# A change to a kernel

A Trainium2 kernel in raw Bass. Each change is traced through the code before it is run; then its result is given, and at the end why.

## The inputs

From the reference program:

~~~python
D_MODEL = 1024
BATCH = 1
SEQ = 1024
DEPTH = 1
HEAD_DIM = 64
SWA_Q_HEADS = 8
SWA_KV_HEADS = 2
SWA_GROUP = SWA_Q_HEADS // SWA_KV_HEADS
WINDOW = 128
BLOCK = 128
FOX_HEADS = 8
SWA_WIDTH = SWA_Q_HEADS * HEAD_DIM
SWA_KV_WIDTH = SWA_KV_HEADS * HEAD_DIM
FOX_WIDTH = FOX_HEADS * HEAD_DIM
NUM_BUCKETS = 32
MAX_DISTANCE = 128
PEER_HEADS = 8
N_KEYS = 128
N_EXPERTS = N_KEYS * N_KEYS
PEER_TOPK = 16
PEER_QDIM = 128
PEER_HALF = PEER_QDIM // 2
PEER_CHUNK = 128
N_MOD = 6
EPS = 1e-6
NEG = -1e30
IN_SPLITS = (SWA_WIDTH, SWA_KV_WIDTH, SWA_KV_WIDTH, FOX_WIDTH, FOX_WIDTH, FOX_WIDTH, FOX_HEADS, D_MODEL, D_MODEL)
IN_WIDTH = sum(IN_SPLITS)
IN_OFFSETS = tuple(int(o) for o in np.cumsum(IN_SPLITS)[:-1])
kernel_name = "gated_swa_fox_peer_hybrid"
_drawn_inputs = setup_inputs
def setup_inputs(seed: int = 0) -> dict:
    key = jax.random.key(seed)
    ks = jax.random.split(key, 20)
    f32 = jnp.float32
    nrm = lambda k, shape, s: jax.random.normal(k, shape, f32) * s
    return {
        "x": nrm(ks[0], (BATCH, SEQ, D_MODEL), 1.0),
        "c": nrm(ks[1], (BATCH, D_MODEL), 1.0),
        "norm_mix_g": 1.0 + nrm(ks[2], (DEPTH, D_MODEL), 0.02),
        "norm_ffn_g": 1.0 + nrm(ks[3], (DEPTH, D_MODEL), 0.02),
        "w_ada": nrm(ks[4], (DEPTH, D_MODEL, N_MOD * D_MODEL), 0.5 * D_MODEL ** -0.5),
        "b_ada": nrm(ks[5], (DEPTH, N_MOD * D_MODEL), 0.02),
        "w_in": nrm(ks[6], (DEPTH, D_MODEL, IN_WIDTH), D_MODEL ** -0.5),
        "b_forget": 2.0 + nrm(ks[7], (DEPTH, FOX_HEADS), 0.5),
        "sinks": nrm(ks[8], (DEPTH, SWA_Q_HEADS), 0.5),
        "w_branch_a": nrm(ks[9], (DEPTH, SWA_WIDTH, D_MODEL), SWA_WIDTH ** -0.5),
        "w_branch_b": nrm(ks[10], (DEPTH, FOX_WIDTH, D_MODEL), FOX_WIDTH ** -0.5),
        "w_out": nrm(ks[11], (DEPTH, D_MODEL, D_MODEL), D_MODEL ** -0.5),
        "rel_bias": nrm(ks[12], (NUM_BUCKETS, SWA_Q_HEADS), 0.5),
        "w_query": nrm(ks[13], (DEPTH, D_MODEL, PEER_HEADS * PEER_QDIM), D_MODEL ** -0.5),
        "sub_keys": nrm(ks[14], (DEPTH, PEER_HEADS, 2, N_KEYS, PEER_HALF), PEER_HALF ** -0.5),
        "expert_down": nrm(ks[15], (DEPTH, N_EXPERTS, D_MODEL), D_MODEL ** -0.5),
        "expert_up": nrm(ks[16], (DEPTH, N_EXPERTS, D_MODEL), 0.3),
        "final_norm_g": 1.0 + nrm(ks[17], (D_MODEL,), 0.02),
    }
def setup_inputs(seed=0):
    import zlib
    import numpy as np
    out = dict(_drawn_inputs(seed))
    spreads = {}
    factors = {'norm_mix_g': 8.0,
     'norm_ffn_g': 7.541,
     'b_ada': 4.055,
     'b_forget': 2.716,
     'sinks': 104.297,
     'rel_bias': 3.675,
     'final_norm_g': 22.616}
    for name, (base, spread) in spreads.items():
        noise = np.random.default_rng([zlib.crc32(name.encode()), seed]).standard_normal(out[name].shape)
        drawn = base * np.exp(spread * noise) if base else spread * noise
        out[name] = __import__('jax').numpy.asarray(drawn.astype(out[name].dtype))
    for name, factor in factors.items():
        out[name] = (out[name] * factor).astype(out[name].dtype)
    return out
~~~

## The kernel

This version passes the check below. Parts that the changes do not touch are left out, as marked.

~~~python
from contextlib import ExitStack
import numpy as np
import concourse.bass as bass
from concourse import mybir
F32 = mybir.dt.float32
F32R = mybir.dt.float32r
U32 = mybir.dt.uint32
BF16 = mybir.dt.bfloat16
ALU = mybir.AluOpType
ACT = mybir.ActivationFunctionType
AX = mybir.AxisListType
P = 128
D = 1024
KT = D // P
S = 1024
TT = S // P
HALF = 512
NH = S // HALF
HD = 64
# ... lines 20 to 35 left out
SCALE = HD ** -0.5
# ... lines 37 to 53 left out
class Memory:
# ... lines 55 to 58 left out
    def at(self, name, shape, kb, dt=F32):
        return self.nc.alloc_sbuf_tensor_at(name, shape, dt, offset=SBUF_BASE + int(kb * 1024))
    def sem(self, name):
        return self.nc.alloc_semaphore(name)
    def stage(self, fn, *args):
        with self.nc.cleanup_on_exit():
            fn(self.nc, self, *args)
# ... lines 66 to 94 left out
class NormEnd:
    UNITS = NH * KT
    FULL = 4
    GRP = TT // NH
    def __init__(self, nc, m, t, name, which, rows, scaled, banks, kb):
        self.nc, self.m, self.t, self.which = nc, m, t, which
        self.rows, self.scaled, self.banks = rows, scaled, banks
# ... lines 102 to 107 left out
    def turn(self, pe, u):
# ... lines 109 to 113 left out
        for i in range(self.GRP):
            mm = self.nc.tensor.transpose(self.m.psum[:, u % self.banks, i * P:(i + 1) * P],
                                          self.rows[:, self.GRP * g + i, k * P:(k + 1) * P], self.t.ident[:])
        mm.then_inc(self.turned, 1)
    def lo(self, eng, engine, sem, u):
        g, k = divmod(u, KT)
        cols = slice(g * HALF, (g + 1) * HALF)
# ... lines 121 to 123 left out
    def scalar(self, act):
        t = self.t
        for u in range(self.UNITS):
# ... lines 127 to 130 left out
            self.nc.scalar.activation(self.full[:, u % self.FULL], self.m.psum[:, u % self.banks], ACT.Identity,
                                      bias=t.shift[:, self.which, k:k + 1], scale=t.gain[:, self.which, k:k + 1]) \
# ... lines 133 to 146 left out
def first_norm(nc, m, t, a):
# ... lines 148 to 157 left out
    rows = m.at("fn_rows", [9 * KT, P], 167)
# ... lines 159 to 174 left out
    GRP = end.GRP
    with nc.Block() as block:
        @block.sync
        def _(sp):
# ... lines 179 to 186 left out
            for src, n in ((a.c, 1), (a.b_ada, 6), (a.norm_mix_g, 1), (a.norm_ffn_g, 1)):
                sp.dma_start(rows[at:at + n * KT, :], src[0].rearrange("(k p) -> k p", p=P)).then_inc(small, 16)
# ... lines 189 to 203 left out
        def _(act):
            act.wait_ge(cturned, 1)
            nc.scalar.activation(t.cols[:], m.psum[:, 6, 0:9 * KT], ACT.Copy).then_inc(columns, 1)
# ... lines 207 to 221 left out
        def _(dve):
            def scale(g):
                c = slice(GRP * g, GRP * g + GRP)
# ... lines 225 to 235 left out
            for k in range(KT):
# ... lines 237 to 249 left out
                if k == 3 or k == 7:
                    scale(k // 4)
# ... lines 252 to 260 left out
        def _(pe):
            pe.wait_ge(small, 64)
            nc.tensor.transpose(m.psum[:, 6, 0:9 * KT], rows[:], t.ident[0:9 * KT, 0:9 * KT]).then_inc(cturned, 1)
# ... lines 264 to 277 left out
        mm = nc.tensor.matmul(out, l_lo(k), r_hi(k), start=False, stop=k == steps - 1)
    return mm
def projections(nc, m, t, a):
# ... lines 281 to 304 left out
    with nc.Block() as block:
# ... lines 306 to 325 left out
        def _(act):
            def split(g, u, n=P):
# ... lines 328 to 330 left out
                nc.scalar.activation(w_hi[:, u, :, 0:n], raw[:, u, :, 0:n], ACT.Copy).then_inc(hi, 1)
            def q_step(g, u):
                split(g + 1, 1 - u)
                act.wait_ge(done, g + 1)
                nc.scalar.activation(t.qkvT[:, g], m.psum[:, 2 * u:2 * u + 2], ACT.Copy).then_inc(out, 1)
# ... lines 336 to 378 left out
        def _(pool):
# ... lines 380 to 387 left out
            for n in range(MODS * KT):
# ... lines 389 to 394 left out
                for h in range(2):
                    cols = slice(h * PART, (h + 1) * PART)
# ... lines 397 to 414 left out
        def _(pe):
            def chunk(g, u, n=P):
# ... lines 417 to 419 left out
                for h in range(NH):
                    cols = slice(h * HALF, (h + 1) * HALF)
# ... lines 422 to 441 left out
def values(nc, m, t, a):
    fl = m.at("v_forget", [FOX_HEADS, S], 188)
    fe = m.at("v_forget_exp", [FOX_HEADS, S], 192)
    one = m.at("v_ones", [FOX_HEADS, S], 196)
# ... lines 446 to 454 left out
    copied = m.sem("v_copied")
    lined = m.sem("v_lined")
    linec = m.sem("v_line_copied")
    wrote = m.sem("v_line_written")
    bands = m.sem("v_bands")
    vchunks = [5, 14, 15, 16, 17]
    with nc.Block() as block:
        @block.sync
        def _(sp):
            sp.dma_start(pick[:], a.line_const[0:BUCKETS, :]).then_inc(small, 16)
            sp.dma_start(outside[:], a.line_const[BUCKETS:BUCKETS + 1, :].partition_broadcast(FOX_HEADS)) \
                .then_inc(small, 16)
            sp.dma_start(rel[:], a.rel_bias).then_inc(small, 16)
            for g in range(2):
                for half in range(2):
                    sp.dma_start(t.kdup[half * HD:(half + 1) * HD, g], t.qkvT[g * HD:(g + 1) * HD, 4]) \
                        .then_inc(bands, 16)
            sp.dma_start(t.negsink[:], a.sinks.partition_broadcast(P)).then_inc(bands, 16)
            sp.wait_ge(linec, 1)
            sp.dma_start(t.line_dram, line[:].unsqueeze(1).to_broadcast([FOX_HEADS, P, LINE])).then_inc(wrote, 16)
            sp.wait_ge(wrote, 16)
            for h in range(FOX_HEADS):
                src = bass.AP(t.line_dram.tensor, h * P * LINE + P - 1, [[LINE - 1, P], [1, 2 * P]])
                sp.dma_start(t.band[:, h], src).then_inc(bands, 16)
            sp.wait_ge(bands, 16 * (5 + FOX_HEADS))
        @block.tensor
        def _(pe):
            pe.wait_ge(small, 48)
            nc.tensor.matmul(m.psum[0:FOX_HEADS, 7, 0:LINE], rel[:], pick[:], start=True, stop=True) \
                .then_inc(lined, 1)
            for n, c in enumerate(vchunks):
                for q in range(2):
                    u = 2 * n + q
                    if u >= 4:
                        pe.wait_ge(copied, u - 3)
                    for i in range(4):
                        mm = nc.tensor.transpose(m.psum[:, 2 + u % 4, i * P:(i + 1) * P],
                                                 t.qkvT[:, c, (4 * q + i) * P:(4 * q + i + 1) * P], t.ident[:])
                    mm.then_inc(turned, 1)
        @block.scalar
        def _(act):
            act.wait_ge(fv, 1)
            nc.scalar.activation(fe[:], fl[:], ACT.Abs).then_inc(fx, 1)
            act.wait_ge(fx, 1)
            nc.scalar.activation(fe[:], fe[:], ACT.Exp, scale=-1.0).then_inc(fx, 1)
            act.wait_ge(fx, 2)
            nc.scalar.activation(fe[:], fe[:], ACT.Ln, bias=1.0).then_inc(fx, 1)
        @block.gpsimd
        def _(pool):
            nc.gpsimd.memset(one[:], 1.0).then_inc(fo, 1)
        @block.vector
        def _(dve):
            z = m.psum[0:FOX_HEADS, 0:2]
            nc.vector.tensor_scalar(fl[:], z, t.bfl[:, 0:1], None, ALU.add).then_inc(fv, 1)
            dve.wait_ge(lined, 1)
            dve.wait_ge(small, 48)
            nc.vector.tensor_tensor(line[:], m.psum[0:FOX_HEADS, 7, 0:LINE], outside[:], ALU.add) \
                .then_inc(linec, 1)
            dve.wait_ge(fv, 1)
            dve.wait_ge(fx, 1)
            nc.vector.tensor_scalar(fl[:], fl[:], -1.0, 0.0, ALU.mult, ALU.max).then_inc(fv, 1)
            for n in range(len(vchunks)):
                for q in range(2):
                    u = 2 * n + q
                    dve.wait_ge(turned, u + 1)
                    nc.vector.tensor_copy(t.v[:, 4 * q:4 * q + 4, n * P:(n + 1) * P],
                                          m.psum[:, 2 + u % 4].rearrange("p (i c) -> p i c", c=P)).then_inc(copied, 1)
            dve.wait_ge(fv, 2)
            dve.wait_ge(fx, 3)
            nc.vector.tensor_tensor(fe[:], fe[:], fl[:], ALU.add).then_inc(fv, 1)
            dve.wait_ge(fv, 3)
            dve.wait_ge(fo, 1)
            nc.vector.tensor_tensor_scan(t.negF[:], one[:], fe[:], 0.0, ALU.mult, ALU.add).then_inc(fv, 1)
            dve.wait_ge(bands, 16 * (5 + FOX_HEADS))
            nc.vector.tensor_scalar(t.negsink[:], t.negsink[:], -1.0, None, ALU.mult).then_inc(copied, 1)
def hold(eng, t):
    eng.sem_inc(t.passed, 1)
def attention(nc, m, t):
    JOBS = [(br, par, n) for br in (0, 1) for par in (0, 1) for n in range(TT)]
    NJ = len(JOBS)
# ... lines 535 to 541 stand in the diff
    pT = m.at("at_pT", [P, 2, S], 192)
    b_st = m.at("at_band", [P, 2, 2 * P], 200)
    mx = m.at("at_max", [P, NJ], 202)
    nm = m.at("at_negmax", [P, NJ], 202.25)
    rs = m.at("at_rowsum", [P, NJ], 202.5)
    se = m.at("at_sinkexp", [P, NJ], 202.75)
# ... lines 548 to 553 stand in the diff
    k_win = m.sem("at_staged_k_window")
    b_win = m.sem("at_staged_band")
    negf_out = m.sem("at_negF_out")
    negf_in = [m.sem(f"at_negF_in{i}") for i in range(2)]
    scored = m.sem("at_scored")
    maxed = m.sem("at_maxed")
    negated = m.sem("at_negated")
    expd = m.sem("at_exp")
    sunk = m.sem("at_sink_exp")
    turned = m.sem("at_turned")
    copied_a = m.sem("at_copied_act")
    copied_v = m.sem("at_copied_dve")
    weighted = m.sem("at_weighted")
    dens = m.sem("at_denominators")
    inv = m.sem("at_inverted")
    normed = m.sem("at_normed")
    def keys(job):
        br, par, n = job
        return list(range(0 if br == 0 else max(n - 1, 0), n + 1))
    groups = [[keys(j)[x:x + 4] for x in range(0, len(keys(j)), 4)] for j in JOBS]
    before = [sum(len(g) for g in groups[:j]) for j in range(NJ + 1)]
    NGR = before[NJ]
    assert NGR % 2 == 0 and NJ % len(scs) == 0
    NC = NGR // 2
    def after(eng, sem, count):
        at_least(eng, sem, count + 1)
    def groups_before(i, j):
        return i * NGR + before[j] if j >= 0 else (i - 1) * NGR + before[NJ + j]
    def copies(eng, copy, mine, sem, i, j):
        for x, grp in enumerate(groups[j]):
            G = before[j] + x
            if G % 2 != mine:
                continue
            after(eng, turned, i * NGR + (G + 1))
            after(eng, weighted, i * NJ + (j - 1))
            w = len(grp) * P
            copy(pT[:, j % 2, x * HALF:x * HALF + w], flat[:, (4 + G % 2) * HALF:(4 + G % 2) * HALF + w]) \
                .then_inc(sem, 1)
    def pairs(eng, body):
        with eng.Fori(0, PAIRS - 1) as i:
            body(i, False)
        body(PAIRS - 1, True)
    def run(i, last, j, *stages):
        for stage, ahead in stages:
            if j + ahead < NJ:
                stage(i, j + ahead)
            elif not last:
                stage(i + 1, j + ahead - NJ)
    with nc.Block() as block:
        @block.sync
        def _(sp):
            def load(i, par):
                h = i * 2 + par
                row = t.negf_dram[h:h + 1, :] if isinstance(h, int) else t.negf_dram[bass.ds(h, 1), :]
                sp.dma_start(nf[:, par], row.partition_broadcast(P)).then_inc(negf_in[par], 16)
            sp.dma_start(t.negf_dram, t.negF[:]).then_inc(negf_out, 16)
            sp.wait_ge(negf_out, 16)
            for par in range(2):
                load(0, par)
            with sp.Fori(0, PAIRS - 1) as i:
                for par in range(2):
                    after(sp, maxed, i * NJ + (par + 1) * TT)
# ... lines 616 to 621 stand in the diff
                hold(pool, t)
                nc.gpsimd.tensor_copy(k_st[:, 1], t.kdup[:, i // 2]).then_inc(k_win, 1)
                after(pool, maxed, i * NJ)
                hold(pool, t)
                for par in range(2):
                    nc.gpsimd.tensor_copy(b_st[:, par], t.band[:, i * 2 + par]).then_inc(b_win, 1)
                if not last:
                    after(pool, scored, i * NJ + FOX)
                    hold(pool, t)
                    nc.gpsimd.tensor_copy(k_st[:, 0], t.qkvT[:, i + 11]).then_inc(k_fox, 1)
            pairs(pool, pair)
        @block.tensor
        def _(pe):
            for sem in (scored, turned, weighted):
# ... lines 636 to 647 stand in the diff
                k0, w = ks[0] * P, len(ks) * P
                for h in range(0, w, HALF):
# ... lines 650 to 657 stand in the diff
                mm.then_inc(scored, 1)
            def turn(i, j):
                pe.wait_ge(expd, i * NJ + (j + 1))
                k0 = keys(JOBS[j])[0]
                for x, grp in enumerate(groups[j]):
                    G = before[j] + x
                    after(pe, copied_v if G % 2 else copied_a, i * NC + G // 2)
                    for y, kt in enumerate(grp):
                        o = (4 + G % 2) * HALF + y * P
                        mm = nc.tensor.transpose(flat[:, o:o + P], scs[j % 4][:, (kt - k0) * P:(kt - k0 + 1) * P],
                                                 t.ident[:])
                    mm.then_inc(turned, 1)
            def weigh(i, j):
                br, par, n = JOBS[j]
                G = before[j + 1]
                after(pe, copied_a, i * NC + (G + 1) // 2)
                after(pe, copied_v, i * NC + G // 2)
                after(pe, normed, i * NJ + max(j - 1, 0))
                ks = keys(JOBS[j])
                for y, kt in enumerate(ks):
                    col = i * P + (P + par * HD) if br == 0 else (i // 2) * HD
                    mm = nc.tensor.matmul(m.psum[:, 6 + j % 2, 0:HD], pT[:, j % 2, y * P:(y + 1) * P],
                                          t.v[:, kt, bass.ds(col, HD)], start=y == 0, stop=y == len(ks) - 1)
                mm.then_inc(weighted, 1)
            def pair(i, last):
                for j in range(NJ):
                    run(i, last, j, (score, AHEAD_S), (turn, 1), (weigh, 0))
            for j in range(AHEAD_S):
                score(0, j)
            turn(0, 0)
            pairs(pe, pair)
        @block.scalar
        def _(act):
            act.sem_inc(copied_a, 1)
            def exp(i, j):
                br, par, n = JOBS[j]
                w = len(keys(JOBS[j])) * P
                act.wait_ge(negated, i * NJ + (j + 1))
                nc.scalar.activation(scs[j % 4][:, 0:w], scs[j % 4][:, 0:w], ACT.Exp,
                                     bias=nm[:, j:j + 1], accum_out=rs[:, j:j + 1]).then_inc(expd, 1)
                if br == 1:
                    nc.scalar.activation(se[:, j:j + 1], t.negsink[:, bass.ds(i * 2 + par, 1)], ACT.Exp,
# ... lines 700 to 718 stand in the diff
            pairs(act, pair)
        @block.vector
        def _(dve):
            for sem in (maxed, copied_v, normed):
                dve.sem_inc(sem, 1)
            def maximum(i, j):
                br, par, n = JOBS[j]
                w = len(keys(JOBS[j])) * P
                if br == 0 and n == 0:
                    dve.wait_ge(negf_in[par], i * 16 + 16)
                if j == FOX:
                    dve.wait_ge(b_win, i * 2 + 2)
                after(dve, turned, groups_before(i, j - 3))
                after(dve, scored, i * NJ + (j + 1))
                hold(dve, t)
                bias = nf[:, par, 0:w] if br == 0 else b_st[:, par, 2 * P - w:2 * P]
                nc.vector.tensor_tensor_reduce(scs[j % 4][:, 0:w], flat[:, 2 * (j % 2) * HALF:][:, 0:w], bias,
                                               1.0, -3e38, ALU.add, ALU.max, mx[:, j:j + 1]).then_inc(maxed, 1)
                after(dve, maxed, i * NJ + (j + 1))
                if br == 0:
                    nc.vector.tensor_scalar(nm[:, j:j + 1], mx[:, j:j + 1], -1.0, None, ALU.mult) \
                        .then_inc(negated, 1)
                else:
                    nc.vector.tensor_scalar(nm[:, j:j + 1], mx[:, j:j + 1], -1.0,
                                            t.negsink[:, bass.ds(i * 2 + par, 1)], ALU.mult, ALU.min) \
                        .then_inc(negated, 1)
            def copy(i, j):
                copies(dve, nc.vector.tensor_copy, 1, copied_v, i, j)
            def divide(i, j):
                br, par, n = JOBS[j]
                dve.wait_ge(expd, i * NJ + (j + 1))
                den = rs
                if br == 1:
                    w = j - FOX
                    dve.wait_ge(sunk, i * NS + (w + 1))
                    nc.vector.tensor_tensor(dn[:, j:j + 1], rs[:, j:j + 1], se[:, j:j + 1], ALU.add) \
                        .then_inc(dens, 1)
                    dve.wait_ge(dens, i * NS + (w + 1))
                    den = dn
                nc.vector.reciprocal(rc[:, j:j + 1], den[:, j:j + 1]).then_inc(inv, 1)
                dve.wait_ge(inv, i * NJ + (j + 1))
                after(dve, weighted, i * NJ + (j + 1))
                nc.vector.tensor_scalar(t.o[:, 1 - br, n, bass.ds(i * P + par * HD, HD)],
                                        m.psum[:, 6 + j % 2, 0:HD], rc[:, j:j + 1], None, ALU.mult) \
                    .then_inc(normed, 1)
            def pair(i, last):
                for j in range(NJ):
                    run(i, last, j, (maximum, AHEAD_S), (copy, 1), (divide, 0))
            for j in range(AHEAD_S):
                maximum(0, j)
            copy(0, 0)
            pairs(dve, pair)
def mixing(nc, m, t, a):
    KB = 4
    oT_hi = m.at("mx_oT_hi", [P, 2 * KB, S], 52, F32R)
    oT_lo = m.at("mx_oT_lo", [P, 2 * KB, S], 84, F32R)
    raw = m.at("mx_raw", [P, 2, 2 * KB, P], 180)
    w_hi = m.at("mx_w_hi", [P, 2, 2 * KB, P], 188, F32R)
    w_lo = m.at("mx_w_lo", [P, 2, 2 * KB, P], 196, F32R)
    gate = m.at("mx_gate", [P, 2, 2, S], 20)
    part = m.at("mx_part", [P, 2, S], 36)
    mix = m.at("mx_sum", [P, 2, S], 44)
    landed = [m.sem(f"mx_w_landed{i}") for i in range(2)]
    gated = [m.sem(f"mx_gate_landed{i}") for i in range(2)]
    turned = m.sem("mx_turned")
    o_hi = m.sem("mx_o_hi")
    o_lo = m.sem("mx_o_lo")
    hi = m.sem("mx_hi")
    lo = m.sem("mx_lo")
    done = m.sem("mx_done")
    scaled = m.sem("mx_scaled")
    summed = m.sem("mx_summed")
    m_hi = m.sem("mx_m_hi")
    m_lo = m.sem("mx_m_lo")
    UNITS = 2 * KB * NH
    with nc.Block() as block:
        @block.sync
        def _(sp):
            w_a = a.w_branch_a[0].rearrange("(k p) (c n) -> c p k n", p=P, n=P)
            w_b = a.w_branch_b[0].rearrange("(k p) (c n) -> c p k n", p=P, n=P)
# ... lines 799 to 812 left out
        def _(pe):
# ... lines 814 to 822 left out
            def chunk(g, u):
# ... lines 824 to 826 left out
                for br in range(2):
                    for h in range(NH):
                        cols = slice(h * HALF, (h + 1) * HALF)
                        mm = three_pass(nc, m.psum[:, 4 * u + 2 * br + h],
                                        lambda k: w_hi[:, u, br * KB + k], lambda k: w_lo[:, u, br * KB + k],
                                        lambda k: oT_hi[:, br * KB + k, cols],
                                        lambda k: oT_lo[:, br * KB + k, cols], KB)
# ... lines 834 to 836 left out
        def _(act):
            for x in range(UNITS):
                c, h = divmod(x, NH)
                act.wait_ge(turned, x + 1)
                nc.scalar.activation(oT_hi[:, c, h * HALF:(h + 1) * HALF], m.psum[:, x % 8], ACT.Copy) \
                    .then_inc(o_hi, 1)
            def split(g, u):
# ... lines 844 to 846 left out
                nc.scalar.activation(w_hi[:, u], raw[:, u], ACT.Copy).then_inc(hi, 1)
            def step(g, u, last=False):
# ... lines 849 to 851 left out
                hold(act, t)
                nc.scalar.activation(t.mixT_hi[:, g], mix[:, u], ACT.Copy).then_inc(m_hi, 1)
# ... lines 854 to 862 left out
        def _(dve):
            for x in range(UNITS):
                c, h = divmod(x, NH)
                cols = slice(h * HALF, (h + 1) * HALF)
# ... lines 867 to 869 left out
            def step(g, u):
                dve.wait_ge(done, g + 1)
                dve.wait_ge(gated[u], (g - u) * 16 + 32)
                for br in range(2):
                    if not (isinstance(g, int) and g == 0):
                        dve.wait_ge(summed, g)
                    b = 4 * u + 2 * br
                    nc.vector.tensor_tensor(part[:, br], m.psum[:, b:b + 2].rearrange("p b n -> p (b n)"),
                                            gate[:, u, br], ALU.mult).then_inc(scaled, 1)
# ... lines 879 to 884 left out
        def _(pool):
# ... lines 886 to 889 left out
            def step(g, u, last=False):
# ... lines 891 to 893 left out
                hold(pool, t)
# ... lines 895 to 900 left out
def out_and_norm(nc, m, t, a):
    SLOTS = 4
    GRP = TT // NH
# ... lines 904 to 927 left out
    with nc.Block() as block:
        @block.sync
        def _(sp):
            for k in range(KT):
# ... lines 932 to 934 left out
                if k >= KT - NH:
                    h = k - (KT - NH)
                    rows = slice(h * GRP * P, (h + 1) * GRP * P)
                    sp.dma_start(x[:, h * GRP:(h + 1) * GRP], a.x[0, rows, :].rearrange("(i p) n -> p i n", p=P)) \
# ... lines 939 to 945 left out
        def _(act):
            for k in range(KT):
                act.wait_ge(w_landed[k % SLOTS], 16 * (k // SLOTS + 1))
                nc.scalar.activation(w_hi[:, k], raw[:, k % SLOTS], ACT.Copy).then_inc(hi, 1)
# ... lines 950 to 969 left out
        def _(pe):
            def product(b, i, h, k):
                rows = slice(i * P, (i + 1) * P)
                cols = slice(h * HALF, (h + 1) * HALF)
                out = m.psum[:, b]
                nc.tensor.matmul(out, t.mixT_hi[:, k, rows], w_hi[:, k, cols], start=k == 0, stop=False)
                nc.tensor.matmul(out, t.mixT_hi[:, k, rows], w_lo[:, k, cols], start=False, stop=False)
                return nc.tensor.matmul(out, t.mixT_lo[:, k, rows], w_hi[:, k, cols], start=False,
# ... lines 978 to 993 left out
        def _(dve):
            def scale(g):
                c = slice(GRP * g, GRP * g + GRP)
# ... lines 997 to 1006 left out
            for g in range(NH * TT):
                i, h = divmod(g, NH)
                cols = slice(h * HALF, (h + 1) * HALF)
# ... lines 1010 to 1017 left out
                if g == NH * TT - 4:
                    scale(0)
            scale(1)
# ... lines 1021 to 1033 left out
class Ahead:
    def __init__(self, nc, m, t, a, name, first, count):
# ... lines 1036 to 1041 left out
        self.out = m.at(name + "gelu", [P, 2, S], 7)
# ... lines 1043 to 1048 left out
    def load(self, sp, n, u):
        at_least(sp, self.turned, n - 1)
        e = n + self.first
        rows = slice(e * P, (e + 1) * P) if isinstance(e, int) else bass.ds(e * P, P)
        sp.dma_start(self.raw[:, u], self.a.expert_down[0, rows, :]).then_inc(self.landed[u], 16)
# ... lines 1054 to 1065 left out
    def split(self, act, n, u):
# ... lines 1067 to 1069 left out
        self.nc.scalar.activation(self.full[:], turned, ACT.Copy).then_inc(self.hi_done, 1)
        at_least(act, self.gelued, n * 2 - 2)
        self.nc.scalar.activation(self.hi[:, u].rearrange("p k n -> p (k n)"), turned, ACT.Copy) \
# ... lines 1073 to 1078 left out
    def product(self, out, u, h, k):
        cols = slice(h * HALF, (h + 1) * HALF)
        mm = self.nc.tensor.matmul
# ... lines 1082 to 1096 left out
def routing(nc, m, t, a):
# ... lines 1098 to 1101 left out
    qT = m.at("r_qT", [P, 2, S], 108)
    knat = m.at("r_keys", [P, 2 * PEER_HEADS, HD], 116)
# ... lines 1104 to 1159 left out
    with nc.Block() as block:
# ... lines 1161 to 1185 left out
        def _(pe):
# ... lines 1187 to 1194 left out
            def query(g, u, unit):
                pe.wait_ge(lo, g + 1)
                for h in range(NH):
                    at_least(pe, drained, unit + (h - 1))
                    cols = slice(h * HALF, (h + 1) * HALF)
# ... lines 1200 to 1209 left out
            def score(g, u, pair):
# ... lines 1211 to 1216 left out
                for i in (2 * pair, 2 * pair + 1):
                    for s in range(2):
                        rows = slice(s * HD, (s + 1) * HD)
                        mm = nc.tensor.matmul(score_at(i, s), qT[rows, u, i * P:(i + 1) * P], kst[rows, u],
# ... lines 1221 to 1245 left out
        def _(act):
            for q in range(2):
                act.wait_ge(kturned, q + 1)
                nc.scalar.activation(kT[:, 4 * q:4 * q + 4], m.psum[:, 2 + q].rearrange("p (h k) -> p h k", k=P),
                                     ACT.Copy).then_inc(kcopied, 1)
            def split(g, u, unit):
                act.wait_ge(landed[u], (g - u) * 8 + 16)
                at_least(act, produced, unit)
                nc.scalar.activation(w_hi[:, u], raw[:, u], ACT.Copy).then_inc(hi, 1)
            def queries(g, u, unit):
                if not (isinstance(g, int) and g < 2):
                    act.wait_ge(scored, g * PAIRS_T - PAIRS_T)
                hold(act, t)
                nc.scalar.activation(kst[:, u], kT[:, g], ACT.Copy).then_inc(kstaged, 1)
                for h in range(NH):
                    act.wait_ge(produced, unit + (h + 1))
                    nc.scalar.activation(qT[:, u, h * HALF:(h + 1) * HALF], m.psum[:, h], ACT.Copy) \
# ... lines 1263 to 1299 left out
        def _(dve):
            def held(g):
                if not isinstance(g, int):
                    hold(dve, t)
# ... lines 1304 to 1442 left out
def gate_table(nc, m, t, a):
# ... lines 1444 to 1447 left out
    GS = S // GT // STEPS
    BS = TB // GT // GS
    out = m.at("g_table", [P, 2, P, TB], 84)
    rT = m.at("g_routeT", [P, 3, S], 148)
    g_hi = m.at("g_hi", [P, S], 160, F32R)
    g_lo = m.at("g_lo", [P, S], 164, F32R)
# ... lines 1454 to 1471 left out
    with nc.Block() as block:
# ... lines 1473 to 1538 left out
        def _(pool):
            ah.rest(pool, 0, 0)
            pool.wait_ge(lo, 1)
            def step(n, u):
                for y in range(GS):
# ... lines 1544 to 1546 left out
                    if not isinstance(g, int):
                        hold(pool, t)
# ... lines 1549 to 1555 left out
        def _(act):
            ah.split(act, 0, 0)
            act.wait_ge(copied, 6)
            nc.scalar.activation(g_hi[:], rT[:, 2], ACT.Copy).then_inc(hi, 1)
            def step(n, q):
# ... lines 1561 to 1563 left out
                for y in range(GS):
# ... lines 1565 to 1567 left out
                    nc.scalar.activation(out[:, buf, :, tok:tok + GT],
                                         m.psum[:, 4 + y % 4].rearrange("p (c e) -> p e c", e=P), ACT.Copy) \
# ... lines 1570 to 1577 left out
        def _(sp):
            def step(n, q):
# ... lines 1580 to 1583 left out
                if q % BS == BS - 1:
                    sp.wait_ge(out_s, n * GS + GS)
                    tok = (n + 1) * (GS * GT) - TB
                    words = slice(tok * P, (tok + TB) * P) if isinstance(tok, int) else bass.ds(tok * P, TB * P)
# ... lines 1588 to 1593 left out
def experts(nc, m, t, a, out):
    acc = t.acc
    W_hi = m.at("e_w_hi", [P, 4, S], 116, F32R)
    W_lo = m.at("e_w_lo", [P, 4, S], 132, F32R)
# ... lines 1598 to 1603 left out
    Gc = m.at("e_table", [P, 2, S], 7)
    Wg = m.at("e_gelu", [P, S], 15)
# ... lines 1606 to 1640 left out
    GRP = TT // NH
# ... lines 1642 to 1649 left out
    with nc.Block() as block:
        @block.sync
        def _(sp):
            def rows(src, g):
# ... lines 1654 to 1656 left out
            def load_left(g, u, ahead):
# ... lines 1658 to 1661 left out
                src = plane(t.gelus, chunk(g, True)) if ahead else rows(a.expert_down, chunk(g, False))
                sp.dma_start(left[:, u], src).then_inc(l_land[u], 16)
            def load_up(g, u, ahead):
                at_least(sp, u_lo, g - 1)
                sp.dma_start(Uraw[:, u], rows(a.expert_up, chunk(g, ahead))).then_inc(u_land[u], 16)
# ... lines 1667 to 1673 left out
            def step(g, q, ahead):
# ... lines 1675 to 1677 left out
                if isinstance(g, int) and g == 0:
                    load_up(g, u, ahead)
                    for buf in range(2):
                        sp.wait_ge(t.table_stored[buf], 16 * S // TABLE_TOKENS // 2)
# ... lines 1682 to 1698 left out
        def _(pe):
# ... lines 1700 to 1705 left out
            def activations(g):
                pe.wait_ge(dt_lo, g + 1)
                for h in range(NH):
                    at_least(pe, gelu, g * 2 + (h - 1))
                    cols = slice(h * HALF, (h + 1) * HALF)
# ... lines 1711 to 1713 left out
            def up_part(g, q):
# ... lines 1715 to 1717 left out
                for j in range(8 * c, 8 * c + 8):
                    at_least(pe, acc_d, g * 8 + (j - 3 - 8 * (c + 2)))
                    rows = slice((j // 2) * P, (j // 2 + 1) * P)
                    cols = slice((j % 2) * HALF, (j % 2 + 1) * HALF)
                    three_pass(nc, m.psum[:, 4 + j % 4], lambda k: W_hi[:, pair + k, rows],
                               lambda k: W_lo[:, pair + k, rows], lambda k: U_hi[:, pair + k, cols],
# ... lines 1724 to 1736 left out
        def _(act):
            def downT(g):
                act.wait_ge(turned, g + 1)
                at_least(act, a_done, g * 2)
                nc.scalar.activation(DT_hi[:].rearrange("p k n -> p (k n)"),
                                     m.psum[:, 2:4].rearrange("p b n -> p (b n)"), ACT.Copy).then_inc(dt_hi, 1)
            def step(g, q, ahead):
# ... lines 1744 to 1754 left out
                nc.scalar.activation(W_hi[:, q], Gc[:, q % 2], ACT.Copy).then_inc(w_hi, 1)
                act.wait_ge(u_land[q % 2], (g - q % 2) * 8 + 16)
                nc.scalar.activation(U_hi[:, q], Uraw[:, q % 2], ACT.Copy).then_inc(u_hi, 1)
# ... lines 1758 to 1771 left out
        def _(dve):
# ... lines 1773 to 1795 left out
            def means(g):
                c = slice(GRP * g, GRP * g + GRP)
# ... lines 1798 to 1800 left out
            def invert(g):
                c = slice(GRP * g, GRP * g + GRP)
# ... lines 1803 to 1812 left out
            def step(g, q, ahead):
# ... lines 1814 to 1817 left out
                for h in range(NH):
                    if not ahead:
                        dve.wait_ge(gelu, g * 2 + (h + 1))
                    cols = slice(h * HALF, (h + 1) * HALF)
# ... lines 1822 to 1881 left out
def build(nc, args, line_const, out):
    a = Arrays(args, line_const)
    with ExitStack() as ctx:
# ... lines 1885 to 1903 left out
        t.negF = m.at("negF", [FOX_HEADS, S], 15)
        t.hT_hi = m.at("hT_hi", [P, KT, S], 20, F32R)
        t.hT_lo = m.at("hT_lo", [P, KT, S], 52, F32R)
        t.qkvT = m.at("qkvT", [P, QKV_CHUNKS, S], 84)
        t.v = m.at("v", [P, TT, 5 * P], 156)
        t.kdup = m.at("kdup", [P, 2, S], 68)
        t.band = m.at("band", [P, FOX_HEADS, 2 * P], 76)
        t.o = m.at("o", [P, 2, TT, HALF], 20)
        t.mixT_hi = m.at("mixT_hi", [P, KT, S], 116, F32R)
        t.mixT_lo = m.at("mixT_lo", [P, KT, S], 148, F32R)
        t.route = m.at("route", [P, 3, TT, P], 192)
        t.acc = m.at("acc", [P, TT, D], 84)
        t.gates = m.dram("gates", [2 * KT, P, S])
        t.line_dram = m.dram("bias_line", [FOX_HEADS, P, LINE])
        t.negf_dram = m.dram("negf_rows", [FOX_HEADS, S])
        t.x1 = m.dram("x1", [S, D])
        t.gelus = m.dram("gelus_ahead", [AHEAD, P, S])
        t.table = m.dram("gate_table", [P, S // TABLE_TOKENS * N_CHUNKS * TABLE_TOKENS])
        m.stage(constants, t)
        m.stage(first_norm, t, a)
        m.stage(projections, t, a)
        m.stage(values, t, a)
        m.stage(attention, t)
        m.stage(mixing, t, a)
        m.stage(out_and_norm, t, a)
        m.stage(routing, t, a)
        m.stage(gate_table, t, a)
        m.stage(experts, t, a, out)
_INS = ["x", "c", "norm_mix_g", "norm_ffn_g", "w_ada", "b_ada", "w_in", "b_forget", "sinks", "w_branch_a",
        "w_branch_b", "w_out", "rel_bias", "w_query", "sub_keys", "expert_down", "expert_up", "final_norm_g"]
def kernel(**inputs):
# ... lines 1935 to 1940 left out
    for name in _INS:
        arr = _np.ascontiguousarray(inputs[name])
        arrays[f"in_{name}"] = arr
        args[name] = nc.dram_tensor(f"in_{name}", arr.shape, _mybir.dt.from_np(arr.dtype),
# ... lines 1945 to 1948 left out
    out = nc.dram_tensor("out", (1, S, D), _mybir.dt.float32, kind="ExternalOutput").ap()
# ... lines 1950 to 1952 left out
~~~

## The check

Each version is built for the chip and then run in the instruction-level simulator with its race detector on. The run must end, and the outputs must be finite and agree with the reference within bounds. A version can fail by a data race, a semaphore race, a deadlock, NaN or inf, wrong values, a read of memory that it has not written, or a refusal by the build. The simulator fills memory that was never written with NaN and refuses most reads of bytes that still belong to an earlier tile.

## Change 1, to the kernel above

~~~diff
--- before.py
+++ after.py
@@ -535,7 +535,7 @@
     NS = sum(1 for j in JOBS if j[0] == 1)
     FOX = NJ - NS
     AHEAD_S = 3
-    q_st = m.at("at_q", [P, 2, S], 52)
+    q_st = m.at("at_q", [P, 2, 2, S], 140)
     k_st = m.at("at_k", [P, 2, S], 60)
     nf = m.at("at_negF", [P, 2, S], 176)
     scs = [m.at(f"at_scores{x}", [P, S], kb) for x, kb in enumerate((184, 188, 11, 203.75))]
@@ -548,6 +548,7 @@
     dn = m.at("at_denominator", [P, NJ], 203)
     rc = m.at("at_reciprocal", [P, NJ], 203.25)
     flat = m.psum[:].rearrange("p b n -> p (b n)")
+    q_zero = m.sem("at_q_zeroed")
     q_fox = m.sem("at_staged_q_fox")
     q_win = m.sem("at_staged_q_window")
     k_fox = m.sem("at_staged_k_fox")
@@ -616,6 +617,9 @@
                     load(i + 1, par)
         @block.gpsimd
         def _(pool):
+            for par in range(2):
+                nc.gpsimd.memset(q_st[(1 - par) * HD:(2 - par) * HD, :, par], 0.0).then_inc(q_zero, 1)
+            pool.wait_ge(q_zero, 2)
             nc.gpsimd.tensor_copy(k_st[:, 0], t.qkvT[:, 10]).then_inc(k_fox, 1)
             def pair(i, last):
                 after(pool, scored, i * NJ)
@@ -636,12 +640,13 @@
                 pe.sem_inc(sem, 1)
             def score(i, j):
                 br, par, n = JOBS[j]
-                rows = slice(par * HD, (par + 1) * HD)
+                if isinstance(i, int) and i == 0 and j == 0:
+                    pe.wait_ge(q_zero, 2)
                 if j == 0:
-                    pe.wait_ge(q_fox, i + 1)
+                    pe.wait_ge(q_fox, i * 2 + 2)
                     pe.wait_ge(k_fox, i + 1)
                 if j == FOX:
-                    pe.wait_ge(q_win, i + 1)
+                    pe.wait_ge(q_win, i * 2 + 2)
                     pe.wait_ge(k_win, i + 1)
                 after(pe, maxed, i * NJ + (j - 1))
                 ks = keys(JOBS[j])
@@ -650,8 +655,8 @@
                     x = min(HALF, w - h)
                     diag = h + x == w and br == 0
                     o = (2 * (j % 2)) * HALF + h
-                    mm = nc.tensor.matmul(flat[:, o:o + x], q_st[rows, br, n * P:(n + 1) * P],
-                                          k_st[rows, br, k0 + h:k0 + h + x], start=True, stop=not diag)
+                    mm = nc.tensor.matmul(flat[:, o:o + x], q_st[:, br, par, n * P:(n + 1) * P],
+                                          k_st[:, br, k0 + h:k0 + h + x], start=True, stop=not diag)
                     if diag:
                         mm = nc.tensor.matmul(flat[:, o + x - P:o + x], t.ident[:], t.mask[:],
                                               start=False, stop=True)
@@ -700,19 +705,23 @@
                                          bias=nm[:, j:j + 1], scale=-1.0).then_inc(sunk, 1)
             def copy(i, j):
                 copies(act, lambda o, x: nc.scalar.activation(o, x, ACT.Copy), 0, copied_a, i, j)
+            def stage(br, c, sem):
+                for par in range(2):
+                    rows = slice(par * HD, (par + 1) * HD)
+                    if not isinstance(c, int):
+                        hold(act, t)
+                    nc.scalar.activation(q_st[rows, br, par], t.qkvT[rows, c], ACT.Copy, scale=SCALE) \
+                        .then_inc(sem, 1)
             def pair(i, last):
                 for j in range(NJ):
                     run(i, last, j, (exp, AHEAD_S), (copy, 1))
                     if j == 0:
                         after(act, scored, i * NJ)
-                        hold(act, t)
-                        nc.scalar.activation(q_st[:, 1], t.qkvT[:, i], ACT.Copy, scale=SCALE).then_inc(q_win, 1)
+                        stage(1, i, q_win)
                     if j == FOX and not last:
                         after(act, scored, i * NJ + FOX)
-                        hold(act, t)
-                        nc.scalar.activation(q_st[:, 0], t.qkvT[:, i + 7], ACT.Copy, scale=SCALE) \
-                            .then_inc(q_fox, 1)
-            nc.scalar.activation(q_st[:, 0], t.qkvT[:, 6], ACT.Copy, scale=SCALE).then_inc(q_fox, 1)
+                        stage(0, i + 7, q_fox)
+            stage(0, 6, q_fox)
             for j in range(AHEAD_S):
                 exp(0, j)
             copy(0, 0)
~~~

### Trace

1. The hunks in order.
- Hunk 1: `q_st` goes from `[P, 2, S]` at 52 KiB to `[P, 2, 2, S]` at 140 KiB, fp32, indexed `[partition, br, par, token]`.
- Hunk 2: new semaphore `q_zero`.
- Hunk 3: Pool issues two memsets on half-partition slices of `q_st`, each incrementing `q_zero`, then waits for `q_zero >= 2`.
- Hunk 4: `score` drops `rows`, adds a PE wait on `q_zero` at i=0, j=0, and raises the `q_fox` and `q_win` waits from `i + 1` to `i * 2 + 2`.
- Hunk 5: the score matmul takes `q_st[:, br, par, ...]` and `k_st[:, br, ...]` over 128 partitions; PSUM banks are unchanged.
- Hunk 6: `stage` replaces each ScalarE staging copy with two 64-partition copies, each incrementing `q_fox` or `q_win`.

2. Size and place of `q_st`. Per partition it holds 2·2·1024·4 = 16384 bytes, so it covers 140 to 156 KiB. The planes are (br0,par0) 140–144, (br0,par1) 144–148, (br1,par0) 148–152, (br1,par1) 152–156. `t.v` starts at 156 and holds 8·640·4 = 20480 bytes, 156 to 176, so `q_st` ends exactly where `t.v` begins. `nf` at 176, `pT` at 192, `t.o` at 20–52, `k_st` at 60–68, `kdup` at 68–76 and `band` at 76–84 lie outside the range.

3. Does `q_st` land on live chunks of `t.qkvT`? `t.qkvT` starts at 84 KiB with 4 KiB per chunk. `vchunks = [5, 14, 15, 16, 17]` gives at least 18 chunks, and 84 + 18·4 = 156 matches the start of `t.v`. Chunk c sits at 84 + 4c, so 140–156 is chunks 14 to 17. The input splits give chunks 0–3 window q, 4 window k, 5 window v, 6–9 fox q, 10–13 fox k, 14–17 fox v. `q_st` aliases the fox value chunks exactly.

4. Are chunks 14–17 read in `attention`? Head counts and `t.band[:, i * 2 + par]` over 8 heads give PAIRS = 4. The reads are `t.qkvT[:, 10]`, `t.qkvT[:, i + 11]` for i = 0..2 (11 to 13), and `stage` on c = i (0 to 3), 6, and `i + 7` (7 to 9). The highest is 13, ending at 84 + 14·4 = 140. The only printed readers of 14–17 are the PE transposes in `values`. Those increment `turned`, and VectorE waits `dve.wait_ge(turned, u + 1)` up to 10 inside that block. The printed parts of later stages do not name `t.qkvT`.

5. Order across the stage boundary. The Pool memset is the first Pool instruction of `attention`, and it writes bytes that the PE transposes of `values` read. The end of `nc.Block()` and `cleanup_on_exit` are library code, not printed. The printed lines show what the boundary must give: Pool's `tensor_copy(k_st[:, 1], t.kdup[:, i // 2])` reads data written by DMAs of `values` that Pool never waited on, and SP stores `t.negF` written by VectorE with no wait in `attention`. Both need a join between `values` and `attention`, and that same join, if it takes in every engine of `values`, covers the memset.

6. The memsets. For par=0 the slice is `q_st[64:128, :, 0]`, for par=1 `q_st[0:64, :, 1]`, both branches each. GpSimd writes SBUF with 64 partitions starting at 64 or 0, with free dims [2, 1024] and an outer step of 2048 elements. That step stays inside the row and fits the 16-bit step field. The two writes touch disjoint partitions. `q_zero` reaches 2 only after both complete, and both waiters ask for 2, so no partial count satisfies them.

7. The staging copies. For par=0 the copy writes `q_st[0:64, br, 0]`, for par=1 `q_st[64:128, br, 1]`. These are the complements of the memset slices, so ScalarE's first `stage(0, 6, q_fox)` can overlap the memsets in time without sharing a byte. Input and output start on the same partition. Together the memsets and the copies write all 128 partitions of each plane under the name `q_st` before PE reads it. The zero halves are never rewritten in the loop.

8. PE's wait on the zeros. The prologue `score(0, j)` passes a Python 0, so the wait is emitted once, before the first matmul. Inside `Fori`, `i` and `i + 1` are loop values and the test is false; the tail has i = 3. The wait holds the PE instruction stream, so every later matmul, including the first window read of planes (1, par), issues after it. `pool.wait_ge(q_zero, 2)` waits only on Pool's own two writes and forms no cycle.

9. Counting `q_fox`. NJ = 32, NS = 16, FOX = 16. The prologue stage gives 2, and `score(0, 0)` waits for 2. Trip i=0 at j=16 stages chunk 7 and brings 4; `score(1, 0)` waits 1·2+2 = 4. Trip 2 brings 8, and `score(3, 0)` waits 8. The last trip stages nothing. Could later increments fill a wait early? Increments 3 and 4 come after `after(act, scored, i * NJ + FOX)`, which needs fox scores 0–15 of trip i complete, so they cannot precede the wait for 2. Each wait is met by exactly its own pair.

10. Counting `q_win`. Trip i at j=0 brings it to 2i+2: 2, 4, 6, 8. `score(i, 16)` waits the same values. The restaging for trip i follows `after(act, scored, i * NJ)`, meaning all 32i earlier scores are complete, the window jobs 16–31 of trip i−1 included. The write-after-read on `q_st[:, 1]` is closed by that line, and the one on `q_st[:, 0]` by the FOX wait of step 9. ScalarE's place in its stream is unchanged, so no new wait cycle appears.

11. `hold`. It is now issued when `c` is a loop value: twice per stage inside `Fori`, and not at all in the tail, where c = 3 is static. `t.passed` therefore gets 4 ScalarE increments per trip from these places instead of 2. No printed line waits on `t.passed`; its allocation is left out. The printed `if not isinstance(g, int): hold(...)` in `routing` and `gate_table` ties it to a `g` that is a loop value, and the new code keeps one `hold` before each copy whose `c` is a loop value.

12. Values. The matmul contracts over 128 partitions: lhsT [128, 128], rhs [128, x ≤ 512], fp32, output in one bank. For par=0, rows 64–127 of q are 0, so the other head's keys add 0 provided they are finite and written. `k_st[:, 0]` and `k_st[:, 1]` are copied over all 128 partitions, the latter from `kdup`, whose two halves are both filled by the `half` loop. The waits on `k_fox` and `k_win` cover whole copies. The scores equal the old ones, and the mask matmul and `start` flags are untouched.

13. Weighing. No certain fault turned up in placement, counts or values. The riskiest new access is PE reading the zeroed halves of `q_st`, which alias chunks 14–17 of `t.qkvT`; `pe.wait_ge(q_zero, 2)` closes it, and the stage join of step 5 closes the overwrite. Residual risk lies in the changed `hold` pattern and in the race detector's treatment of the aliased bytes. The version is expected to pass.

Verdict before the run: it passes the check (chance of passing: 85 in 100).

### Result

The version passed the check.

## Why change 1 passed

A near version failed with a data race:

~~~text
RaceCondition: Serialization hazard (Pool instruction with Q7 core 0 writing SBUF partitions 64-79 then Pool instruction with Q7 core 4 writing SBUF partitions 64-79): the earlier instruction is Pool instruction #176 and engine Pool is only synchronized with Pool instructions through #175 when the current instruction issues; two Q7 cores both reading, or both writing, the same 16 SBUF partitions at the same time can corrupt data and hang the Pool engine (seen on trn2 hardware). Make the Pool engine wait for the earlier instruction's completion before it issues the current one.
Earlier instruction:
[cut]
~~~

From that version to this one:

~~~diff
--- before.py
+++ after.py
@@ -620,4 +620,5 @@
             for par in range(2):
                 nc.gpsimd.memset(q_st[(1 - par) * HD:(2 - par) * HD, :, par], 0.0).then_inc(q_zero, 1)
+            pool.wait_ge(q_zero, 2)
             nc.gpsimd.tensor_copy(k_st[:, 0], t.qkvT[:, 10]).then_inc(k_fox, 1)
             def pair(i, last):
~~~

The change most easily breaks on the Pool queue. The first memset writes `q_st[64:128, :, 0]`, starting at partition 64. Q7 cores in a Pool compute instruction are counted from the operand's start partition, so core 0 serves partitions 64-79. The next full-height instruction, `nc.gpsimd.tensor_copy(k_st[:, 0], t.qkvT[:, 10])`, starts at partition 0, so core 4 serves 64-79. The two share no bytes, yet the message states the rule: two Q7 cores both writing, or both reading, the same 16 partitions at once can corrupt data and hang Pool on trn2. The Trainium skill, GPSIMD Engine Reference, adds that consecutive Pool instructions are no barrier between cores: each core moves on once its own share is done.

`pool.wait_ge(q_zero, 2)` holds the copy until both memsets complete. The near version lacks only that line, and its message shows core 0 against core 4 on 64-79; the message is cut before it names the pair, but that memset is the only Pool write of `attention` that starts at partition 64, and that copy is the first full-height Pool write after it. The second memset (partitions 0-63, cores 0-3) shares no partitions with the first. The kernel before the change had that copy as Pool's first instruction of `attention`, with no offset memset before it.

The trace in hindsight. The forecast reached the pass while missing the real risk. Step 13 named PE reading the zeroed halves as riskiest; the exposed place was the memset starting at partition 64 followed by the `k_st[:, 0]` copy. Step 8 judged `pool.wait_ge(q_zero, 2)` only as forming no cycle, and step 6 checked only the memsets against each other. Steps 2-4, 7, 9 and 10 carried the rest, and their numbers recount. Step 5 rested on the unprinted stage join, step 11 on the unprinted `t.passed`, step 4 on an inferred PAIRS = 4. The result settles the aliasing with chunks 14-17 and the `hold` pattern for the simulator, not for the chip.

To carry over. When a change adds a Pool instruction whose operand starts at a nonzero partition, map Q7 cores from each operand's start and check the neighbouring Pool instructions: where different cores write (or read) the same 16 partitions, even of different tensors, a wait on the earlier one's completion must stand between them.
